# A change to a kernel

A Trainium2 kernel in Tile for eight cores. Each change is traced through the code before it is run; then its result is given, and at the end why.

## The inputs

From the reference program:

~~~python
D_MODEL = 1024
BATCH = 1
SEQ = 1024
DEPTH = 2
GRID_W = 64
N_EVEN = (DEPTH + 1) // 2
N_ODD = DEPTH // 2
EPS = 1e-6
DA_HEADS = 4
DA_HEAD_DIM = 64
DA_WIDTH = DA_HEADS * 2 * DA_HEAD_DIM
Q_BLOCK = 128
T5_BUCKETS = 32
T5_MAX_DIST = 128
LRU_WIDTH = D_MODEL // 2
LRU_BLOCKS = 8
LRU_BLOCK = LRU_WIDTH // LRU_BLOCKS
CONV_W = 4
CONV_PAD = (2, 1)
LRU_C = 8.0
EVEN_IN = 4 * DA_WIDTH + 2 * LRU_WIDTH
EVEN_MIX = DA_WIDTH + LRU_WIDTH
NA_HEADS = 16
NA_HEAD_DIM = 64
NA_WIDTH = NA_HEADS * NA_HEAD_DIM
NA_WIN_R = 8
NA_WIN_C = 16
ODD_IN = 4 * NA_WIDTH
kernel_name = "hybrid_diffattn_rglru_natten_encoder"
_drawn_inputs = setup_float32
def setup_float32(seed: int = 0) -> dict:
    key = jax.random.key(0)
    ks = jax.random.split(key, 24)
    f32 = jnp.float32
    D = D_MODEL
    nrm = lambda k, shape, s: jax.random.normal(k, shape, f32) * s
    a0 = jax.random.uniform(ks[16], (N_EVEN, 2, LRU_WIDTH), f32, 0.9, 0.999)
    p0 = a0 ** (1.0 / LRU_C)
    lru_lambda = jnp.log(p0) - jnp.log1p(-p0)
    return {
        "x": nrm(ks[0], (BATCH, SEQ, D), 1.0),
        "c": nrm(ks[1], (BATCH, D), 1.0),
        "ada_w": nrm(ks[2], (DEPTH, D, 3 * D), 0.5 * D ** -0.5),
        "ada_b": nrm(ks[3], (DEPTH, 3 * D), 0.01),
        "norm_g": 1.0 + nrm(ks[4], (DEPTH, D), 0.02),
        "final_g": 1.0 + nrm(ks[5], (D,), 0.02),
        "t5_table": nrm(ks[6], (DA_HEADS, T5_BUCKETS), 0.5),
        "even_w_in": nrm(ks[7], (N_EVEN, D, EVEN_IN), D ** -0.5),
        "even_w_out": nrm(ks[8], (N_EVEN, EVEN_MIX, D), EVEN_MIX ** -0.5),
        "da_lam": nrm(ks[9], (N_EVEN, 4, DA_HEAD_DIM), 0.1),
        "da_subln_g": 1.0 + nrm(ks[10], (N_EVEN, 2 * DA_HEAD_DIM), 0.02),
        "lru_conv_w": nrm(ks[11], (N_EVEN, CONV_W, LRU_WIDTH), CONV_W ** -0.5),
        "lru_conv_b": nrm(ks[12], (N_EVEN, LRU_WIDTH), 0.01),
        "lru_w_a": nrm(ks[13], (N_EVEN, 2, LRU_BLOCKS, LRU_BLOCK, LRU_BLOCK), LRU_BLOCK ** -0.5),
        "lru_b_a": nrm(ks[14], (N_EVEN, 2, LRU_WIDTH), 0.01),
        "lru_w_x": nrm(ks[15], (N_EVEN, 2, LRU_BLOCKS, LRU_BLOCK, LRU_BLOCK), LRU_BLOCK ** -0.5),
        "lru_b_x": nrm(ks[17], (N_EVEN, 2, LRU_WIDTH), 0.01),
        "lru_lambda": lru_lambda,
        "odd_w_in": nrm(ks[18], (N_ODD, D, ODD_IN), D ** -0.5),
        "odd_w_out": nrm(ks[19], (N_ODD, NA_WIDTH, D), NA_WIDTH ** -0.5),
        "na_rpb": nrm(ks[20], (N_ODD, NA_HEADS, 2 * NA_WIN_R - 1, 2 * NA_WIN_C - 1), 0.3),
    }
def setup_float32(seed=0):
    import zlib
    import numpy as np
    out = dict(_drawn_inputs(seed))
    spreads = {}
    factors = {'norm_g': 5.652,
     't5_table': 6.088,
     'da_lam': 8.0,
     'da_subln_g': 8.0,
     'lru_conv_b': 4.292,
     'lru_b_a': 8.0,
     'lru_b_x': 8.0,
     'na_rpb': 7.455}
    for name, (base, spread) in spreads.items():
        noise = np.random.default_rng([zlib.crc32(name.encode()), seed]).standard_normal(out[name].shape)
        drawn = base * np.exp(spread * noise) if base else spread * noise
        out[name] = __import__('jax').numpy.asarray(drawn.astype(out[name].dtype))
    for name, factor in factors.items():
        out[name] = (out[name] * factor).astype(out[name].dtype)
    return out
def setup_inputs():
    return {k: jnp.asarray(v).astype(jnp.bfloat16) for k, v in setup_float32(0).items()}
~~~

## The kernel

This version passes the check below.

~~~python
import numpy as np
import ml_dtypes
import concourse.bass as bass
from concourse import mybir
from concourse.libnrt import PhysicalAddress
from concourse.replica_groups import get_dma_mask_from_physical, logical_to_physical_core_id
BF = mybir.dt.bfloat16
HF = mybir.dt.float16
F32 = mybir.dt.float32
A = mybir.AluOpType
AF = mybir.ActivationFunctionType
X = mybir.AxisListType.X
ALL = ("core_a", "core_b", "hbm")
GROUPS = [list(range(8))]
EPS = 1e-6
NEG = -1.0e30
def input_shard_spec():
    return {
        "x": (None, ALL, None),
        "ada_w": (None, None, ALL),
        "ada_b": (None, ALL),
        "lru_conv_w": (None, None, ALL),
        "lru_conv_b": (None, ALL),
        "lru_w_a": (None, None, ALL, None, None),
        "lru_w_x": (None, None, ALL, None, None),
        "lru_b_a": (None, None, ALL),
        "lru_b_x": (None, None, ALL),
        "lru_lambda": (None, None, ALL),
    }
def _bucket(rel):
    nb, max_exact = 16, 8
    n = np.abs(rel)
    nf = np.maximum(n, 1).astype(np.float32)
    large = max_exact + (
        np.log(nf / np.float32(max_exact)) / np.float32(np.log(128 / max_exact)) * np.float32(nb - max_exact)
    ).astype(np.int32)
    large = np.minimum(large, nb - 1)
    return np.where(rel > 0, nb, 0) + np.where(n < max_exact, n, large)
def _constants():
    bf = ml_dtypes.bfloat16
    onehot = np.zeros((32, 2048), np.float32)
    rel = np.arange(2047) - 1023
    onehot[_bucket(rel), np.arange(2047)] = 1.0
    p = 127 - np.arange(128)
    rl, c = p // 16, p % 16
    masks = []
    for rh in range(2):
        r = 8 * rh + rl
        rs = np.clip(r - 4, 0, 8)
        kr = 4 * rh + np.arange(12)
        rok = (kr[None] >= rs[:, None]) & (kr[None] < rs[:, None] + 8)
        for cb, c0, w in ((0, 8, 24), (1, 0, 32), (3, 0, 24)):
            qc = 16 * cb + c
            st = np.clip(qc - 8, 0, 48)
            kc = 16 * cb - 8 + c0 + np.arange(w)
            cok = (kc[None] >= st[:, None]) & (kc[None] < st[:, None] + 16)
            masks.append(np.where(rok[:, :, None] & cok[:, None, :], 0.0, NEG).reshape(128, -1))
    ident = np.eye(128, dtype=np.float32)
    packed = np.concatenate([ident, ident[::-1]], axis=1)
    return onehot.astype(bf), packed.astype(np.float16), np.concatenate(masks, axis=1).astype(bf)
def kernel(tc, ins, outs):
    _body(tc, ins, outs, None)
def _body(tc, ins, outs, dbg):
    nc = tc.nc
    with (
        tc.sbuf_pool(name="sb", bufs=1) as sb,
        tc.sbuf_pool(name="wk", bufs=2) as wk,
        tc.psum_pool(name="ps", bufs=2) as ps,
        tc.tile_pool(name="dr", bufs=1, space=bass.MemoryType.DRAM) as dr,
    ):
        E = mybir.EngineType
        with tc.manual_schedule(engines={E.PE, E.Activation}):
            _emit(tc, nc, ins, outs, sb, wk, ps, dr, dbg or (lambda *a: None))
def _emit(tc, nc, ins, outs, sb, wk, ps, dr, dbg):
    oh_np, pk_np, mk_np = _constants()
    oh_d = nc.inline_tensor(oh_np, name="c_onehot")
    pk_d = nc.inline_tensor(pk_np, name="c_packed")
    mk_d = nc.inline_tensor(mk_np, name="c_masks")
    SYNC = mybir.DependencyInfo(mybir.DependencyClass.Sync, mybir.DependencyReason.DATA)
    def pp(shape, dt=F32, name="pp"):
        return ps.tile(shape, dt, name=name, tag="pp", bufs=2)
    def ps2(shape, dt=F32, name="S"):
        return ps.tile(shape, dt, name=name, tag="S", bufs=2)
    def ps1(shape, dt=F32, name="PT"):
        return ps.tile(shape, dt, name=name, tag="PT", bufs=2)
    def load(out, in_, gate=None, eng=None):
        d = (eng or nc.sync).dma_start(out=out, in_=in_)
        if gate is not None:
            tc.add_manual_dep(d.ins, gate.ins.name, SYNC)
        return d
    def warm(n):
        w = ps1([128, 512], name="warm")
        for _ in range(n):
            nc.tensor.matmul(w[:], lhsT=onesb[:], rhs=xrow[:, 0:512], start=True, stop=True)
    nc.scalar.preload_act_table_set("exp_and_others")
    xrow = sb.tile([128, 1024], BF, name="xrow")
    load(xrow[:], ins["x"][0])
    vra = sb.tile([30, 128], BF, name="vra")
    vrb = sb.tile([10, 128], BF, name="vrb")
    nc.vector.memset(vrb[:], 0.0)
    wab = sb.tile([128, 2, 128], BF, name="wab")
    nc.vector.memset(wab[:], 0.0)
    load(vra[0:8, :], ins["c"][0].rearrange("(r f) -> r f", f=128), eng=nc.scalar)
    pk = sb.tile([128, 256], HF, name="pk")
    load(pk[:], pk_d[:, :])
    ident = pk[:, 0:128]
    flip = pk[:, 128:256]
    ada0 = sb.tile([128, 8, 384], BF, name="ada0", tag="ada0")
    ada0_src = ins["ada_w"][0].rearrange("(k p) f -> p k f", p=128)
    load(ada0[:, 0:4], ada0_src[:, 0:4])
    load(vra[8:24, :], ins["norm_g"][:, :].rearrange("l (r f) -> (l r) f", f=128), eng=nc.scalar)
    load(ada0[:, 4:8], ada0_src[:, 4:8])
    load(vra[24:30, :], ins["ada_b"][:, :].rearrange("l (r f) -> (l r) f", f=128), eng=nc.scalar)
    dalam = sb.tile([128, 4, 64], BF, name="dalam")
    load(vrb[2:6, 0:64], ins["lru_conv_w"][0], eng=nc.gpsimd)
    for d in range(2):
        sl = slice(d * 64, (d + 1) * 64)
        load(vrb[1:2, sl], ins["lru_conv_b"][0:1, :], eng=nc.gpsimd)
    load(vrb[7:8, :], ins["lru_b_a"][0].rearrange("d c -> (d c)").unsqueeze(0), eng=nc.gpsimd)
    load(vrb[8:9, :], ins["lru_b_x"][0].rearrange("d c -> (d c)").unsqueeze(0), eng=nc.gpsimd)
    pid_sp = nc.sync.partition_id()
    h_sp = pid_sp // 2
    m_sp = pid_sp % 2
    W0 = sb.tile([128, 8, 640], BF, name="W0", tag="W0")
    win0 = ins["even_w_in"][0].rearrange("(k p) (j c) -> p k j c", p=128, c=512)
    def load_w0(j, gate=None):
        load(W0[:, :, j * 128:(j + 1) * 128], win0[:, :, j, bass.ds(h_sp * 128, 128)], gate)
    t5c = sb.tile([32, 1], BF, name="t5c")
    onehot = sb.tile([32, 2048], BF, name="onehot", tag="oh")
    load(t5c[:], ins["t5_table"][bass.ds(h_sp, 1), :].rearrange("o b -> b o"))
    load(onehot[:], oh_d[:, :])
    load_w0(1)
    load(W0[:, :, 512:576], win0[:, :, 4, bass.ds(pid_sp * 64, 64)])
    load(W0[:, :, 576:640], win0[:, :, 5, bass.ds(pid_sp * 64, 64)])
    mhalf = sb.tile([128, 8], F32, name="mhalf")
    nc.vector.memset(mhalf[:], -0.5)
    mone = sb.tile([128, 1], F32, name="mone")
    nc.vector.memset(mone[:], -1.0)
    ones = sb.tile([128, 128], HF, name="ones")
    nc.vector.memset(ones[:], 1.0)
    onesb = sb.tile([128, 128], BF, name="onesb")
    nc.vector.memset(onesb[:], 1.0)
    cst = sb.tile([128, 3], F32, name="cst")
    nc.vector.memset(cst[:, 0:1], 1.0)
    nc.vector.memset(cst[:, 1:2], float(np.log(0.25)))
    nc.vector.memset(cst[:, 2:3], EPS)
    xpad = sb.tile([64, 1027], HF, name="xpad")
    nc.vector.memset(xpad[:, 0:2], 0.0)
    nc.vector.memset(xpad[:, 1026:1027], 0.0)
    RP = 768
    rz = sb.tile([2, RP], BF, name="rz")
    nc.vector.memset(rz[:], 0.0)
    def rstd_col(ssq, n, cols, name):
        ms = wk.tile([128, cols], F32, name=name + "_ms", tag="rs_ms")
        nc.vector.tensor_scalar(ms[:], ssq, 1.0 / n, EPS, A.mult, A.add)
        r = wk.tile([128, cols], F32, name=name, tag="rs_r")
        nc.gpsimd.tensor_tensor(r[:], ms[:], mhalf[:, 0:cols], A.pow)
        return r
    junk = sb.tile([128, 1024], BF, name="junk")
    identb = sb.tile([128, 128], BF, name="identb")
    nc.vector.tensor_copy(identb[:], ident)
    ssq0 = wk.tile([128, 2], F32, name="ssq0")
    nc.scalar.activation(junk[:, 0:512], xrow[:, 0:512], AF.Square, accum_out=ssq0[:, 0:1])
    load(vrb[9:10, :], ins["lru_lambda"][0].rearrange("d c -> (d c)").unsqueeze(0), eng=nc.scalar)
    load(vrb[0:1, :], ins["da_subln_g"][0:1, :], eng=nc.scalar)
    load(dalam[:].rearrange("p a b -> p (a b)"),
         ins["da_lam"][:, :, :].rearrange("o a b -> o (a b)").to_broadcast([128, 256]), eng=nc.scalar)
    junk2 = sb.tile([128, 512], BF, name="junk2")
    nc.vector.tensor_tensor_reduce(junk2[:], xrow[:, 512:1024], xrow[:, 512:1024], 1.0, 0.0, A.mult, A.add,
                                   accum_out=ssq0[:, 1:2])
    sst = wk.tile([128, 1], F32, name="sst")
    nc.vector.tensor_tensor(sst[:], ssq0[:, 0:1], ssq0[:, 1:2], A.add)
    r0 = rstd_col(sst[:], 1024, 1, "rstd0")
    pv = pp([128, 30], BF, name="pv")
    nc.tensor.transpose(pv[:], vra[:], identb[0:30, 0:30])
    vc = sb.tile([128, 30], F32, name="vc")
    nc.vector.tensor_copy(vc[:], pv[:])
    th = wk.tile([128, 8], F32, name="th")
    nc.scalar.activation(th[:], vc[:, 0:8], AF.Tanh, scale=0.5)
    xh = sb.tile([128, 1024], HF, name="xh", tag="xh")
    for q in range(2):
        nc.vector.tensor_scalar(xh[:, q * 512:(q + 1) * 512], xrow[:, q * 512:(q + 1) * 512], r0[:], None, A.mult)
    cact = sb.tile([128, 8, 2], BF, name="cact")
    def c_act():
        nc.vector.scalar_tensor_tensor(th[:], th[:], 1.0, vc[:, 0:8], A.add, A.mult)
        nc.vector.tensor_scalar(th[:], th[:], 0.5, None, A.mult)
        nc.vector.tensor_copy(cact[:, :, 0], th[:])
        nc.vector.tensor_tensor(cact[:, :, 1], th[:], cact[:, :, 0], A.subtract)
    def mods_mm(l, ada):
        pm = (pp if l == 0 else ps1)([128, 3, 2], name="pm")
        for b in range(3):
            for k in range(8):
                nc.tensor.matmul(pm[:, b, :], lhsT=ada[:, k, b * 128:(b + 1) * 128], rhs=cact[:, k, :],
                                 start=(k == 0), stop=(k == 7))
        return pm
    def mods_sum(l, pm):
        mod = sb.tile([128, 3], F32, name=f"mod{l}")
        nc.vector.tensor_tensor(mod[:], pm[:, :, 0], vc[:, 24 + 3 * l:27 + 3 * l], A.add)
        nc.vector.tensor_tensor(mod[:], pm[:, :, 1], mod[:], A.add)
        return mod
    def amul_of(l, modall):
        mf = modall[:].rearrange("p a b -> p (a b)")
        amul = sb.tile([128, 8], F32, name=f"amul{l}")
        nc.vector.scalar_tensor_tensor(amul[:], mf[:, 8:16], 1.0, vc[:, 8 + 8 * l:16 + 8 * l], A.add, A.mult)
        return mf, amul
    hs0 = sb.tile([128, 2, 8, 64], HF, name="hs0", tag="hs")
    hT = sb.tile([128, 2, 8, 512], HF, name="hT", tag="hbuf")
    modall0 = sb.tile([128, 8, 3], F32, name="modall0")
    with tc.collective(replica_groups=GROUPS, shared_outs=[hT[:], modall0[:]], sems=3) as cc:
        xps = []
        for q in range(2):
            xp = pp([128, 4, 128], HF, name="xhT")
            for k in range(4):
                kk = 4 * q + k
                nc.tensor.transpose(xp[:, k, :], xh[:, kk * 128:(kk + 1) * 128], ident)
            xps.append(xp)
        for c in range(2):
            for q in range(2):
                dst = hs0[:, c, 4 * q:4 * q + 4, :].rearrange("p k (r t) -> p k r t", r=2)
                src = xps[q][:].rearrange("p k (r c t) -> p c k r t", r=2, c=2)[:, c]
                if q == 0:
                    sent = nc.vector.tensor_copy(dst, src)
                else:
                    nc.scalar.copy(dst, src)
        c_act()
        def bc(c):
            return cc.remote_dma_broadcast_einops(hT[:, c], hs0[:, c].rearrange("p k t -> p (k t)"), remote_sem=cc.sems[c],
                                                  repeat="R p f -> S p R f")
        incs = [bc(0)]
        mod0 = mods_sum(0, mods_mm(0, ada0))
        inc2 = cc.remote_dma_broadcast_einops(modall0[:], mod0[:], remote_sem=cc.sems[2], repeat="R p f -> S p R f")
        incs.append(bc(1))
        cc.wait_inc(cc.sems[0], incs[0], acquire=[hT[:, 0]])
        cc.wait_inc(cc.sems[2], inc2, acquire=[modall0[:]])
        cc.wait_inc(cc.sems[1], incs[1], acquire=[hT[:, 1]])
    load_w0(0, sent)
    load_w0(3, sent)
    for d in range(2):
        sl = slice(d * 64, (d + 1) * 64)
        load(wab[sl, 0, sl], ins["lru_w_a"][0, d, 0])
        load(wab[sl, 1, sl], ins["lru_w_x"][0, d, 0])
    pvb = ps1([128, 10], BF, name="pvb")
    nc.tensor.transpose(pvb[:], vrb[:], identb[0:10, 0:10])
    vb = sb.tile([128, 10], F32, name="vb")
    nc.vector.tensor_copy(vb[:], pvb[:])
    ls = wk.tile([128, 2], F32, name="ls")
    for d in range(2):
        nc.vector.tensor_tensor_reduce(junk[:, 0:64], dalam[:, 2 * d, :], dalam[:, 2 * d + 1, :], 1.0, 0.0, A.mult, A.add,
                                       accum_out=ls[:, d:d + 1])
    hb = sb.tile([128, 2], F32, name="hb")
    nc.vector.tensor_scalar(hb[:], vb[:, 7:9], 0.5, None, A.mult)
    subl = sb.tile([128, 1], F32, name="subl")
    nc.vector.tensor_scalar(subl[:], vb[:, 0:1], 0.4, None, A.mult)
    dw = sb.tile([64, 4, 64], HF, name="dw")
    for j in range(4):
        nc.vector.tensor_scalar(dw[:, j, :], ident[0:64, 0:64], vb[0:64, 2 + j:3 + j], None, A.mult)
    nc.scalar.preload_act_table_set("natural_log_exp_and_others")
    le = wk.tile([128, 2], F32, name="le")
    nc.scalar.activation(le[:], ls[:], AF.Exp)
    spa = wk.tile([128, 1], F32, name="spa")
    nc.vector.tensor_scalar(spa[:], vb[:, 9:10], -1.0, None, A.mult)
    nc.vector.tensor_tensor(spa[:], spa[:], vb[:, 9:10], A.min)
    spt = wk.tile([128, 1], F32, name="spt")
    nc.scalar.activation(spt[:], spa[:], AF.Exp)
    spl = wk.tile([128, 1], F32, name="spl")
    nc.scalar.activation(spl[:], spt[:], AF.Ln, bias=cst[:, 0:1])
    nc.scalar.preload_act_table_set("exp_and_others")
    neglam = sb.tile([128, 1], F32, name="neglam")
    nc.vector.scalar_tensor_tensor(neglam[:], le[:, 1:2], -0.2, le[:, 0:1], A.add, A.subtract)
    spm = wk.tile([128, 1], F32, name="spm")
    nc.vector.tensor_scalar(spm[:], vb[:, 9:10], 0.0, None, A.min)
    sp4 = sb.tile([128, 2], F32, name="sp4")
    nc.vector.tensor_tensor(spl[:], spl[:], spm[:], A.subtract)
    nc.vector.tensor_scalar(sp4[:, 0:1], spl[:], -4.0, None, A.mult)
    nc.vector.tensor_scalar(sp4[:, 1:2], spl[:], -8.0, None, A.mult)
    pt5 = ps1([128, 16], name="pt5")
    for q in range(16):
        nc.tensor.matmul(pt5[:, q:q + 1], lhsT=onehot[:, q::16], rhs=t5c[:], start=True, stop=True)
    trow = sb.tile([128, 16], BF, name="trow")
    nc.vector.tensor_copy(trow[:], pt5[:])
    td = dr.tile([1, 2112], BF, name="td")
    load(td[0:1, bass.ds(m_sp * 64, 2048)].rearrange("o (p q) -> (o p) q", q=16), trow[:])
    xTp = ps2([128, 8, 128], BF, name="xTp")
    for k in range(8):
        nc.tensor.transpose(xTp[:, k, :], xrow[:, k * 128:(k + 1) * 128], identb[:])
    xT = sb.tile([128, 8, 128], BF, name="xT")
    nc.scalar.copy(xT[:], xTp[:])
    warm(8)
    mf0, amul0 = amul_of(0, modall0)
    aff = []
    def affine(c):
        for k in range(8):
            t = hT[:, c, :, k * 64:(k + 1) * 64]
            aff.append(nc.vector.tensor_scalar(t, t, amul0[:, k:k + 1], mf0[:, k:k + 1], A.mult, A.add))
    def proj(c, wsl, tag=pp):
        p = tag([128, 512], name="pj")
        for k in range(8):
            nc.tensor.matmul(p[:].rearrange("p (r t) -> p r t", t=64), lhsT=W0[:, k, wsl],
                             rhs=hT[:, c, :, k * 64:(k + 1) * 64], start=(k == 0), stop=(k == 7))
        return p
    pid_pe = nc.tensor.partition_id()
    m_pe = pid_pe % 2
    hTm = hT[:].rearrange("p c r (k m t) -> p c r k m t", m=2, t=32)
    def proj_m(c, wsl, tag=pp):
        p = tag([128, 256], name="pj")
        for k in range(8):
            nc.tensor.matmul(p[:].rearrange("p (r t) -> p r t", t=32), lhsT=W0[:, k, wsl],
                             rhs=hTm[:, c, :, k, bass.ds(m_pe, 1), :], start=(k == 0), stop=(k == 7))
        return p
    kT = sb.tile([128, 16, 2, 32], HF, name="kT")
    vT = sb.tile([128, 16, 2, 32], HF, name="vT")
    qT = sb.tile([128, 4, 128], HF, name="qT")
    sga = sb.tile([128, 512], HF, name="sga")
    tga = sb.tile([128, 512], F32, name="tga", tag="tga")
    sgb = sb.tile([128, 16, 2, 32], HF, name="sgb")
    tgb = sb.tile([128, 16, 2, 32], F32, name="tgb", tag="ta")
    def proj_k(c):
        p = proj(c, slice(128, 256))
        nc.scalar.copy(kT[:, :, c, :], p[:].rearrange("p (r t) -> p r t", t=32))
    pvs = {}
    def proj_v(c):
        pvs[c] = proj(c, slice(256, 384))
    def proj_vc(c):
        nc.vector.tensor_copy(vT[:, :, c, :], pvs[c][:].rearrange("p (r t) -> p r t", t=32))
    def proj_q(c):
        p = proj_m(c, slice(0, 128))
        nc.vector.tensor_scalar(qT[:, 2 * c:2 * c + 2, ::-1], p[:].rearrange("p (b i) -> p b i", i=128), 0.125, None, A.mult)
    def proj_ga(c):
        sl = slice(c * 256, (c + 1) * 256)
        p = proj_m(c, slice(384, 512))
        nc.scalar.activation(tga[:, sl], p[:], AF.Tanh, scale=0.5)
        nc.vector.scalar_tensor_tensor(sga[:, sl], tga[:, sl], 1.0, p[:], A.add, A.mult)
    def proj_xg(c):
        p = proj(c, slice(512, 640))
        pr = p[:].rearrange("p (r t) -> p r t", t=32)
        nc.vector.tensor_copy(xpad[:, 2:1026].rearrange("p (r c t) -> p r c t", c=2, t=32)[:, :, c, :], pr[0:64])
        nc.scalar.activation(tgb[64:128, :, c, :], pr[64:128], AF.Tanh, scale=0.5)
        nc.vector.scalar_tensor_tensor(sgb[64:128, :, c, :], tgb[64:128, :, c, :], 1.0, pr[64:128], A.add, A.mult)
    st = {}
    def att_S(b):
        tiles = []
        for mm in range(2):
            S = ps2([128, 1024])
            lo, hi = mm * 64, (mm + 1) * 64
            for n in range(2):
                nc.tensor.matmul(S[:, n * 512:(n + 1) * 512], lhsT=qT[lo:hi, b, :],
                                 rhs=kT[lo:hi].rearrange("p a b c -> p (a b c)")[:, n * 512:(n + 1) * 512],
                                 start=True, stop=True)
            tiles.append(S)
        st[b] = dict(S=tiles, nS=[], nmx=[], P=[], sm=[], D=[])
    def att_ttr(b, mm):
        nS = wk.tile([128, 1024], F32, name="nS", tag="nS")
        nmx = wk.tile([128, 1], F32, name="nmx", tag="nmx", bufs=6)
        x0 = 544 - 512 * (b % 2) - 32 * (b // 2)
        nc.vector.tensor_tensor_reduce(nS[:], st[b]["S"][mm][:], G[:, x0:x0 + 1024], -1.0, 3.0e38, A.add, A.min,
                                       accum_out=nmx[:])
        st[b]["nS"].append(nS)
        st[b]["nmx"].append(nmx)
    def att_exp(b, mm):
        P = wk.tile([128, 1024], HF, name="P", tag="P", bufs=4)
        sm = wk.tile([128, 1], F32, name="sm", tag="sm", bufs=6)
        nc.scalar.activation(P[:], st[b]["nS"][mm][:], AF.Exp, bias=st[b]["nmx"][mm][:], scale=-1.0, accum_out=sm[:])
        st[b]["P"].append(P)
        st[b]["sm"].append(sm)
    def att_D(b, mm, eng=None):
        eng = eng or nc.vector
        rr = wk.tile([128, 1], F32, name="rr", tag="rr", bufs=6)
        nc.vector.reciprocal(rr[:], st[b]["sm"][mm][:])
        D = wk.tile([128, 128], HF, name="D", tag="D", bufs=6)
        if mm == 0:
            eng.tensor_scalar(D[:], flip, rr[:], None, A.mult)
        else:
            eng.tensor_scalar(D[:], flip, rr[:], neglam[:], A.mult, A.mult)
        st[b]["D"].append(D)
    def att_PT(b):
        st[b]["pt"] = []
        for q in range(2):
            pt = ps1([128, 4, 128], name="pt")
            for j in range(4):
                kb = 4 * q + j
                for mm in range(2):
                    nc.tensor.matmul(pt[:, j, :], lhsT=st[b]["P"][mm][:, kb * 128:(kb + 1) * 128], rhs=st[b]["D"][mm][:],
                                     start=(mm == 0), stop=(mm == 1))
            st[b]["pt"].append(pt)
        st[b]["PT"] = wk.tile([128, 8, 128], HF, name="PTs", tag="PTs", bufs=4)
    def att_PTc(b, q, copy):
        copy(st[b]["PT"][:, 4 * q:4 * q + 4, :], st[b]["pt"][q][:])
    def att_AV(b):
        O = pp([128, 128], name="O")
        for kb in range(8):
            nc.tensor.matmul(O[:], lhsT=st[b]["PT"][:, kb, :], rhs=V[:, kb, :], start=(kb == 0), stop=(kb == 7))
        st[b]["O"] = O
    def att_norm(b):
        O = st[b]["O"]
        osq = wk.tile([128, 128], F32, name="osq")
        oss = wk.tile([128, 1], F32, name="oss")
        nc.scalar.activation(osq[:], O[:], AF.Square, accum_out=oss[:])
        nc.scalar.activation(oss[:], oss[:], AF.Ln, bias=cst[:, 2:3], scale=1.0 / 128)
        nc.scalar.activation(oss[:], oss[:], AF.Exp, scale=-0.5)
        On = wk.tile([128, 128], HF, name="On")
        nc.scalar.mul(On[:], O[:], oss[:])
        st[b]["On"] = On
    def att_out(b):
        OT = ps1([128, 128], HF, name="OT")
        nc.tensor.transpose(OT[:], st[b]["On"][:], ident)
        c, g = b // 2, b % 2
        nc.vector.scalar_tensor_tensor(asends[c][:, 4 * g:4 * g + 4, :].rearrange("p a b -> p (a b)"), OT[:], subl[:],
                                       sga[:, b * 128:(b + 1) * 128], A.mult, A.mult)
    asends = [sb.tile([128, 8, 32], HF, name=f"asend{c}") for c in range(2)]
    G = sb.tile([128, 1568], BF, name="G")
    load(rz[:, 132:132 + 465], ins["na_rpb"][0].rearrange("h a b -> h (a b)")[bass.ds(pid_sp * 2, 2), :])
    rpd = dr.tile([2, RP], BF, name="rpd")
    load(rpd[:], rz[:], eng=nc.gpsimd)
    affine(0)
    wo1h = []
    def load_wo1(q, t, gate):
        w = sb.tile([128, 4, 1024], BF, name=f"wo1{q}", tag=t)
        load(w[:], ins["odd_w_out"][0, q * 512:(q + 1) * 512, :].rearrange("(r p) f -> p r f", p=128), gate)
        wo1h.append(w)
    load_wo1(1, "wo1b", aff[0])
    for j in range(4):
        load(G[32 * j:32 * (j + 1), :], bass.AP(td[:].tensor, 64 + 128 * j, [[1, 32], [1, 1568]]))
    proj_k(0)
    proj_xg(0)
    proj_q(0)
    proj_ga(0)
    affine(1)
    gate = aff[8]
    load_w0(2, gate)
    ada1 = sb.tile([128, 8, 384], BF, name="ada1", tag="ada1")
    load(ada1[:], ins["ada_w"][1].rearrange("(k p) f -> p k f", p=128), gate)
    wo0b = sb.tile([128, 4, 1024], BF, name="wo0b", tag="wo0b")
    wb_src = ins["even_w_out"][0, 512:1024, :].rearrange("(r two p) f -> two p r f", p=64, two=2)
    load(wo0b[64:128], wb_src[0], gate)
    load(wo0b[0:64], wb_src[1], gate)
    wo0a = sb.tile([128, 4, 1024], BF, name="wo0a", tag="ada0")
    load(wo0a[:], ins["even_w_out"][0, 0:512, :].rearrange("(h p) f -> p h f", p=128), gate)
    G1 = sb.tile([128, 2, 500], BF, name="G1")
    mk = sb.tile([128, 1920], BF, name="mk", tag="oh")
    load(mk[:], mk_d[:, :], gate)
    fgb = sb.tile([128, 512], BF, name="fgb")
    for n in range(2):
        load(fgb[64 * n:64 * n + 64, :], ins["final_g"][512 * n:512 * n + 512].unsqueeze(0).to_broadcast([64, 512]), gate)
    for rl in range(8):
        load(G1[16 * rl:16 * rl + 16], bass.AP(rpd[:].tensor, 31 * rl, [[1, 16], [RP, 2], [1, 500]]), eng=nc.gpsimd)
    proj_xg(1)
    proj_k(1)
    xc = sb.tile([128, 1024], HF, name="xc")
    for n in range(2):
        p = ps1([128, 512], name="pcv")
        for j in range(4):
            nc.tensor.matmul(p[0:64, :], lhsT=dw[:, j, :], rhs=xpad[:, n * 512 + j:n * 512 + j + 512],
                             start=(j == 0), stop=(j == 3))
            s0 = 1023 - n * 512 + j
            src = xpad[:, s0 - 511:s0 + 1]
            rev = bass.AP(src.tensor, src.offset + 511, [src.ap[0], [-1, 512]])
            nc.tensor.matmul(p[64:128, :], lhsT=dw[:, j, :], rhs=rev, start=(j == 0), stop=(j == 3))
        nc.scalar.activation(xc[:, n * 512:(n + 1) * 512], p[:], AF.Identity, bias=vb[:, 1:2])
    proj_q(1)
    att_S(0)
    att_ttr(0, 0)
    att_ttr(0, 1)
    ta = sb.tile([128, 1024], F32, name="ta", tag="ta")
    tx = sb.tile([128, 1024], F32, name="tx", tag="tx")
    for n in range(2):
        sl = slice(n * 512, (n + 1) * 512)
        p = ps1([128, 512], name="pz")
        nc.tensor.matmul(p[:], lhsT=wab[:, 0, :], rhs=xc[:, sl], start=True, stop=True)
        nc.scalar.activation(ta[:, sl], p[:], AF.Tanh, bias=hb[:, 0:1], scale=0.5)
        p = ps1([128, 512], name="pz")
        nc.tensor.matmul(p[:], lhsT=wab[:, 1, :], rhs=xc[:, sl], start=True, stop=True)
        nc.scalar.activation(tx[:, sl], p[:], AF.Tanh, bias=hb[:, 1:2], scale=0.5)
    proj_ga(1)
    bj = sb.tile([128, 6], F32, name="bj")
    q1 = sb.tile([128, 4, 256], HF, name="q1")
    k1 = sb.tile([128, 16, 2, 32], HF, name="k1")
    v1 = sb.tile([128, 16, 2, 32], HF, name="v1")
    sg1 = sb.tile([128, 16, 2, 32], HF, name="sg1")
    tg1 = sb.tile([128, 16, 2, 32], HF, name="tg1", tag="tx")
    def proj1(c, j, mid=None):
        p = pp([128, 512], name="pj1")
        for k in range(8):
            if k == 4 and mid is not None:
                mid()
            nc.tensor.matmul(p[:].rearrange("p (r t) -> p r t", t=64), lhsT=W1[:, k, j, :],
                             rhs=h1[:, c, :, k * 64:(k + 1) * 64], start=(k == 0), stop=(k == 7))
        pr = p[:].rearrange("p (r t) -> p r t", t=32)
        if j == 0:
            q1b = q1[:]
            q1r = bass.AP(q1b.tensor, q1b.offset + 512 * c + 255, [q1b.ap[0], [-16, 16], [256, 2], [-1, 16]])
            nc.scalar.activation(q1r, pr.rearrange("p r (b t) -> p r b t", t=16), AF.Identity, bias=bj[:, 4:5], scale=0.125)
        elif j == 1:
            nc.scalar.activation(k1[:, :, c, :], pr, AF.Identity, bias=bj[:, 1:2])
        elif j == 2 and c == 0:
            nc.vector.tensor_scalar(v1[:, :, c, :], pr, bj[:, 2:3], None, A.add)
        elif j == 2:
            nc.scalar.activation(v1[:, :, c, :], pr, AF.Identity, bias=bj[:, 2:3])
        else:
            zgs[c] = wk.tile([128, 16, 32], HF, name="zg", bufs=1)
            if c == 0:
                nc.vector.tensor_scalar(zgs[c][:], pr, bj[:, 3:4], None, A.add)
            else:
                nc.scalar.activation(zgs[c][:], pr, AF.Identity, bias=bj[:, 3:4])
            nc.scalar.activation(tg1[:, :, c, :], zgs[c][:], AF.Tanh, scale=0.5)
    k1g = k1[:].rearrange("p r c t -> p r (c t)")
    v1g = v1[:].rearrange("p r c t -> p r (c t)")
    sg1g = sg1[:].rearrange("p r c t -> p r (c t)")
    zgs = {}
    def na_sg(c):
        nc.vector.scalar_tensor_tensor(sg1[:, :, c, :], tg1[:, :, c, :], 1.0, zgs[c][:], A.add, A.mult)
    def lru_tail():
        for n in range(2):
            p = pp([128, 512], name="ph")
            nc.tensor.matmul(p[64:128, :], lhsT=ident[:, 0:64], rhs=hh[:, n * 512:(n + 1) * 512], start=True, stop=False)
            s0 = 1023 - n * 512
            src = hh[:, s0 - 511:s0 + 1]
            rev = bass.AP(src.tensor, src.offset + 511, [src.ap[0], [-1, 512]])
            nc.tensor.matmul(p[64:128, :], lhsT=ident[:, 64:128], rhs=rev, start=False, stop=True)
            nc.vector.tensor_tensor(bsend[64:128, n * 512:(n + 1) * 512], p[64:128, :],
                                    sgb[64:128].rearrange("p a b c -> p (a b c)")[:, n * 512:(n + 1) * 512], A.mult)
    att_S(1)
    pm1 = mods_mm(1, ada1)
    aa = sb.tile([128, 1024], F32, name="aa", tag="aa")
    a2 = sb.tile([128, 1024], F32, name="a2", tag="sq")
    uu = sb.tile([128, 1024], F32, name="uu", tag="uu")
    mu = sb.tile([128, 1024], F32, name="mu", tag="mu")
    hh = sb.tile([128, 1024], HF, name="hh")
    V = sb.tile([128, 8, 128], HF, name="V")
    vTf = vT[:].rearrange("p a b c -> p (a b c)")
    bsend = sb.tile([128, 1024], HF, name="bsend")
    mixb = sb.tile([128, 8, 128], HF, name="mixb")
    mixas = [sb.tile([128, 8, 32], HF, name=f"mixa{c}") for c in range(2)]
    modall1 = sb.tile([128, 8, 3], F32, name="modall1")
    mixc = sb.tile([128, 4, 128], HF, name="mixc")
    W1 = sb.tile([128, 8, 4, 128], BF, name="W1", tag="ada1")
    win1 = ins["odd_w_in"][0].rearrange("(k p) (j c) -> p k j c", p=128, c=1024)
    x1T = sb.tile([128, 2, 8, 64], F32, name="x1T", tag="sq")
    x1b = sb.tile([128, 2, 8, 64], HF, name="x1b", tag="xh")
    hs1 = sb.tile([128, 2, 8, 64], HF, name="hs1", tag="hs")
    h1 = sb.tile([128, 2, 8, 512], HF, name="h1", tag="hbuf")
    wo1 = []
    Bm = [[[None] * 3 for _ in range(2)] for _ in range(2)]
    def mask(hh_, rh, ty):
        c0, w = ((8, 24), (0, 32), (0, 24))[ty]
        mo = rh * 960 + (0, 288, 672)[ty]
        bt = sb.tile([128, 12, w], BF, name=f"bm{hh_}{rh}{ty}")
        y0 = 124 - 124 * rh + c0
        src = G1[:, hh_, y0:y0 + 372 - 31 + w]
        src = bass.AP(src.tensor, src.offset, [src.ap[0], [31, 12], [1, w]])
        nc.vector.tensor_tensor(bt[:], src, mk[:, mo:mo + 12 * w].rearrange("p (a b) -> p a b", b=w), A.add)
        Bm[hh_][rh][ty] = bt
    dg = sb.tile([128, 8, 128], HF, name="dg", tag="xh2")
    gb = sb.tile([128, 1024], BF, name="gb")
    def gate1():
        p = ps2([128, 2, 512], name="pg")
        for n in range(2):
            nc.tensor.matmul(p[:, n], lhsT=ones[:], rhs=dg[:, 4 * n:4 * n + 4, :].rearrange("p a b -> p (a b)"),
                             start=True, stop=True)
        nc.scalar.copy(gb[:], p[:].rearrange("p a b -> p (a b)"))
    mid = tc.manual_schedule(engines={mybir.EngineType.DVE})
    mid.__enter__()
    midp = tc.manual_schedule(engines={mybir.EngineType.Pool})
    midp.__enter__()
    for j in (1, 0, 2, 3):
        load(W1[:, :, j, :], win1[:, :, j, bass.ds(pid_sp * 128, 128)])
    nc.gpsimd.tensor_scalar(tx[:], tx[:], 1.0, None, A.add)
    nc.gpsimd.tensor_tensor(uu[:], tx[:], xc[:], A.mult)
    att_ttr(1, 0)
    att_ttr(1, 1)
    att_exp(0, 0)
    att_exp(0, 1)
    nc.scalar.activation(aa[:], ta[:], AF.Exp, bias=sp4[:, 0:1], scale=sp4[:, 0:1])
    nc.gpsimd.tensor_tensor(a2[:], aa[:], aa[:], A.mult)
    att_D(0, 0)
    att_D(0, 1)
    mod1 = mods_sum(1, pm1)
    proj_v(0)
    att_S(2)
    proj_vc(0)
    att_exp(1, 0)
    att_PT(0)
    proj_v(1)
    att_D(1, 0)
    att_ttr(2, 0)
    att_exp(1, 1)
    att_D(1, 1)
    att_PTc(0, 0, nc.scalar.copy)
    att_PTc(0, 1, nc.vector.tensor_copy)
    nc.scalar.preload_act_table_set("natural_log_exp_and_others")
    nc.scalar.activation(mu[:], a2[:], AF.Ln, bias=cst[:, 0:1], scale=-0.9999999)
    proj_vc(1)
    att_ttr(2, 1)
    vp = pp([128, 8, 128], HF, name="vp")
    for r in range(8):
        nc.tensor.transpose(vp[:, r, :], vTf[:, r * 128:(r + 1) * 128], ident)
    nc.vector.tensor_copy(V[:], vp[:])
    att_PT(1)
    att_PTc(1, 1, nc.vector.tensor_copy)
    for sl, eng in ((slice(512, 1024), nc.gpsimd), (slice(0, 512), nc.vector)):
        nc.scalar.activation(mu[:, sl], mu[:, sl], AF.Exp, bias=cst[:, 1:2], scale=0.5)
        eng.tensor_tensor(uu[:, sl], uu[:, sl], mu[:, sl], A.mult)
    att_PTc(1, 0, nc.scalar.copy)
    nc.vector.tensor_tensor_scan(hh[:], aa[:], uu[:], 0.0, A.mult, A.add)
    att_AV(0)
    att_S(3)
    att_AV(1)
    att_norm(0)
    att_norm(1)
    att_exp(2, 0)
    att_exp(2, 1)
    warm(6)
    with tc.collective(replica_groups=GROUPS, shared_outs=[mixb[64:128], mixas[0][:], mixas[1][:], modall1[:], h1[:]],
                       sems=6) as cc:
        inc2 = cc.remote_dma_broadcast_einops(modall1[:], mod1[:], remote_sem=cc.sems[3], repeat="R p f -> S p R f")
        cc.wait_inc(cc.sems[3], inc2, acquire=[modall1[:]])
        mixcv = mixc[:].rearrange("p r (a c t) -> p r c a t", a=2, c=2)
        def send_a(c):
            i = cc.remote_dma_broadcast_einops(mixas[c][:], asends[c][:], remote_sem=cc.sems[1 + c], rearrange="R p S f -> S p R f")
            cc.wait_inc(cc.sems[1 + c], i, acquire=[mixas[c][:]])
        ys = {}
        def l0_mm(c, part):
            first = c not in ys
            if first:
                yt = ps2([128, 2, 512], name="yT")
                ys[c] = [yt[:, q, 0:256].rearrange("p (b t) -> p b t", t=64) for q in range(2)]
            for blk in range(8):
                y = ys[c][blk // 4][:, blk % 4, :]
                for h in range(4):
                    flags = dict(start=first and blk % 4 == 0 and h == 0, stop=not first and h == 3, skip_group_check=True)
                    if part == 0:
                        nc.tensor.matmul(y.rearrange("p (a t) -> p a t", a=2), lhsT=wo0b[:, h, blk * 128:(blk + 1) * 128],
                                         rhs=mixcv[:, h, c], **flags)
                    else:
                        nc.tensor.matmul(y, lhsT=wo0a[:, h, blk * 128:(blk + 1) * 128],
                                         rhs=mixas[c][:, 2 * h:2 * h + 2, :].rearrange("p a b -> p (a b)"), **flags)
        def l0_x1(c):
            for blk in range(8):
                y = ys[c][blk // 4][:, blk % 4, :]
                nc.vector.scalar_tensor_tensor(x1T[:, c, blk, :].rearrange("p (a t) -> p a t", a=2),
                                               y.rearrange("p (a t) -> p a t", a=2), mf0[:, 16 + blk:17 + blk],
                                               xT[:, blk, :].rearrange("p (a c t) -> p c a t", a=2, c=2)[:, c], A.mult, A.add)
        sqss = {}
        xas = {}
        def l0_sq(c):
            sqss[c] = wk.tile([128, 8, 64], BF, name="sqs")
            for q in range(2):
                nc.scalar.activation(sqss[c][:, 4 * q:4 * q + 4], x1T[:, c, 4 * q:4 * q + 4], AF.Square)
        def l0_xa(c):
            xas[c] = wk.tile([128, 8, 64], F32, name="xa", bufs=1)
            for k in range(8):
                nc.vector.tensor_scalar(xas[c][:, k], x1T[:, c, k, :], amul1[:, k:k + 1], None, A.mult)
        psss = {}
        def l0_pss(c):
            psss[c] = pp([128, 64], name="pss")
            for blk in range(8):
                nc.tensor.matmul(psss[c][:], lhsT=onesb[:], rhs=sqss[c][:, blk, :], start=(blk == 0), stop=(blk == 7))
        def l0_fin(c):
            pss = psss[c]
            rb = wk.tile([128, 64], F32, name="rb")
            nc.scalar.activation(rb[:], pss[:], AF.Ln, bias=cst[:, 2:3], scale=1.0 / 1024)
            nc.scalar.activation(rb[:], rb[:], AF.Exp, scale=-0.5)
            last = nc.vector.tensor_tensor(hs1[:, c], xas[c][:], rb[:].unsqueeze(1).to_broadcast([128, 8, 64]), A.mult)
            i = cc.remote_dma_broadcast_einops(h1[:, c], hs1[:, c].rearrange("p k t -> p (k t)"), remote_sem=cc.sems[4 + c],
                                               repeat="R p f -> S p R f")
            cc.wait_inc(cc.sems[4 + c], i, acquire=[h1[:, c]])
            return last
        att_out(0)
        att_out(1)
        send_a(0)
        att_D(2, 0, nc.gpsimd)
        lru_tail()
        inc = cc.remote_dma_broadcast_einops(mixb[64:128], bsend[64:128].rearrange("p (s f) -> p s f", s=8),
                                             remote_sem=cc.sems[0], rearrange="R p S f -> S p R f")
        cc.wait_inc(cc.sems[0], inc, acquire=[mixb[64:128]])
        att_D(2, 1, nc.gpsimd)
        mb_src = mixb[64:128].rearrange("p (r two) f -> p two r f", two=2)
        load(mixc[0:64], mb_src[:, 1])
        nc.gpsimd.tensor_copy(mixc[64:128], mb_src[:, 0])
        att_ttr(3, 0)
        att_ttr(3, 1)
        warm(5)
        att_exp(3, 0)
        att_PT(2)
        att_exp(3, 1)
        att_PTc(2, 0, nc.scalar.copy)
        att_PTc(2, 1, nc.vector.tensor_copy)
        att_D(3, 0)
        att_D(3, 1)
        load_wo1(0, "W0", None)
        def fold(r, eng=nc.vector):
            eng.tensor_tensor(wo1[r], wo1[r], gb[:], A.mult)
        wo1 = [wo1h[1 - r // 4][:, r % 4, :] for r in range(8)]
        mf1, amul1 = amul_of(1, modall1)
        sh1 = sb.tile([128, 8, 2], HF, name="sh1")
        nc.vector.tensor_copy(sh1[:, :, 0], mf1[:, 0:8])
        nc.vector.tensor_tensor(sh1[:, :, 1], mf1[:, 0:8], sh1[:, :, 0], A.subtract)
        for k in range(8):
            nc.gpsimd.tensor_scalar(dg[:, k, :], ident, mf1[:, 16 + k:17 + k], None, A.mult)
        mask(0, 0, 0)
        mask(1, 0, 0)
        l0_mm(0, 1)
        l0_mm(0, 0)
        l0_x1(0)
        att_AV(2)
        att_norm(2)
        att_PT(3)
        l0_sq(0)
        att_PTc(3, 0, nc.scalar.copy)
        att_PTc(3, 1, nc.vector.tensor_copy)
        l0_xa(0)
        l0_pss(0)
        fin0 = l0_fin(0)
        att_out(2)
        att_AV(3)
        att_norm(3)
        pb = ps1([128, 4, 2], name="pb")
        for j in range(4):
            for k in range(8):
                nc.tensor.matmul(pb[:, j, :], lhsT=W1[:, k, j, :], rhs=sh1[:, k, :], start=(k == 0), stop=(k == 7))
        gate1()
        nc.vector.tensor_copy(bj[:, 0:4], pb[:, :, 0])
        nc.vector.tensor_tensor(bj[:, 0:4], pb[:, :, 1], bj[:, 0:4], A.add)
        nc.vector.tensor_scalar(bj[:, 4:5], bj[:, 0:1], 0.125, None, A.mult)
        nc.vector.tensor_scalar(bj[:, 5:6], bj[:, 3:4], 0.5, None, A.mult)
        l0_mm(1, 0)
        mask(0, 1, 0)
        mask(1, 1, 0)
        att_out(3)
        send_a(1)
        warm(4)
        fold(6, nc.gpsimd)
        fold(7, nc.gpsimd)
        for rh in range(2):
            mask(0, rh, 1)
            mask(1, rh, 1)
        fold(0)
        l0_mm(1, 1)
        l0_x1(1)
        l0_sq(1)
        l0_xa(1)
        proj1(0, 1)
        l0_pss(1)
        fin = l0_fin(1)
        for c in range(2):
            nc.gpsimd.tensor_copy(x1b[:, c], x1T[:, c])
    midp.__exit__(None, None, None)
    nc.scalar.preload_act_table_set("exp_and_others")
    dbg("q1", q1[:])
    wins = [(0, 24), (8, 32), (24, 32), (40, 24)]
    tiles = [(rh, cb) for cb in range(4) for rh in range(2)]
    nsends = [sb.tile([128, 16, 32], HF, name=f"nsend{c}") for c in range(2)]
    V1 = sb.tile([128, 16, 128], HF, name="V1", tag="aa")
    s1 = {}
    def na_S(i):
        rh, cb = tiles[i]
        w0, w = wins[cb]
        S = ps2([128, 2, 512], name="S1")
        for hd in range(2):
            lo, hi = hd * 64, (hd + 1) * 64
            nc.tensor.matmul(S[:, hd, 0:12 * w], lhsT=q1[lo:hi, cb, (1 - rh) * 128:(2 - rh) * 128],
                             rhs=k1g[lo:hi, 4 * rh:4 * rh + 12, w0:w0 + w], start=True, stop=True)
        s1[i] = dict(S=S, P=[], D=[])
    def na_ttr(i):
        rh, cb = tiles[i]
        n = 12 * wins[cb][1]
        ty = (0, 1, 1, 2)[cb]
        S = s1[i]["S"]
        nS = wk.tile([128, 2, 384], F32, name="nS1", tag="nS")
        P = wk.tile([128, 2, 384], HF, name="P1", tag="P", bufs=4)
        s1[i]["sm"] = []
        for hd in range(2):
            nmx = wk.tile([128, 1], F32, name="nmx1", tag="nmx", bufs=6)
            nc.vector.tensor_tensor_reduce(nS[:, hd, 0:n], S[:, hd, 0:n], Bm[hd][rh][ty][:].rearrange("p a b -> p (a b)"),
                                           -1.0, 3.0e38, A.add, A.min, accum_out=nmx[:])
            sm = wk.tile([128, 1], F32, name="sm1", tag="sm", bufs=6)
            nc.scalar.activation(P[:, hd, 0:n], nS[:, hd, 0:n], AF.Exp, bias=nmx[:], scale=-1.0, accum_out=sm[:])
            s1[i]["P"].append(P[:, hd])
            s1[i]["sm"].append(sm)
    def na_D(i):
        for hd in range(2):
            D = wk.tile([128, 128], HF, name="D1", tag="D", bufs=6)
            rr = wk.tile([128, 1], F32, name="rr1", tag="rr", bufs=6)
            if i >= 5:
                nc.vector.reciprocal(rr[:], s1[i]["sm"][hd][:])
                nc.vector.tensor_scalar(D[:], flip, rr[:], 0.5, A.mult, A.mult)
                s1[i]["D"].append(D)
                continue
            nc.gpsimd.tensor_tensor(rr[:], s1[i]["sm"][hd][:], mone[:], A.pow)
            nc.gpsimd.tensor_scalar(D[:], flip, rr[:], 0.5, A.mult, A.mult)
            s1[i]["D"].append(D)
    def na_PT(i):
        rh, cb = tiles[i]
        ck = 4 * wins[cb][1]
        s1[i]["PT"] = []
        for hd in range(2):
            pt = ps1([128, 3, 128], name="pt1")
            for j in range(3):
                nc.tensor.matmul(pt[0:ck, j, :], lhsT=s1[i]["P"][hd][:, j * ck:(j + 1) * ck], rhs=s1[i]["D"][hd][:],
                                 start=True, stop=True)
            PT = wk.tile([128, 3, 128], HF, name="PT1", tag="PTs", bufs=4)
            if hd == 0:
                nc.scalar.copy(PT[0:ck], pt[0:ck])
            else:
                nc.vector.tensor_copy(PT[0:ck], pt[0:ck])
            s1[i]["PT"].append(PT)
    def na_AV(i):
        rh, cb = tiles[i]
        ck = 4 * wins[cb][1]
        O = pp([128, 128], name="O1")
        for hd in range(2):
            lo, hi = hd * 64, (hd + 1) * 64
            for j in range(3):
                nc.tensor.matmul(O[lo:hi, :], lhsT=V1[0:ck, cb * 4 + rh + j, lo:hi], rhs=s1[i]["PT"][hd][0:ck, j, :],
                                 start=(j == 0), stop=(j == 2))
        cc0 = 16 * (cb % 2)
        nc.vector.tensor_tensor(nsends[cb // 2][:, 8 * rh:8 * rh + 8, cc0:cc0 + 16], O[:].rearrange("p (r c) -> p r c", c=16),
                                sg1g[:, 8 * rh:8 * rh + 8, 16 * cb:16 * cb + 16], A.mult)
    vws = {}
    def v_cp(cb):
        w0, w = wins[cb]
        vws[cb] = sb.tile([128, 16, w], HF, name=f"vw{cb}")
        nc.vector.tensor_copy(vws[cb][:], v1g[:, :, w0:w0 + w])
    def v_tr(cb):
        w = wins[cb][1]
        vps = pp([128, 4, 128], HF, name="vps")
        for rg in range(4):
            nc.tensor.transpose(vps[0:4 * w, rg, :], vws[cb][:, 4 * rg:4 * rg + 4, :].rearrange("p a b -> p (a b)"), ident)
        nc.scalar.copy(V1[0:4 * w, cb * 4:cb * 4 + 4, :], vps[0:4 * w])
    for r in range(1, 5):
        fold(r)
    pair = sb.tile([128, 128], F32, name="pair")
    for n in range(2):
        nc.vector.tensor_tensor(pair[:, 64 * n:64 * n + 64], ident[:, 0:64], ident[:, 64:128], A.add)
    mixns = [sb.tile([128, 8, 64], HF, name=f"mixn{c}") for c in range(2)]
    everys = [sb.tile([128, 8, 512], BF, name=f"every{c}", tag=("ada0", "wo0b")[c]) for c in range(2)]
    obs = [sb.tile([128, 512], BF, name=f"ob{c}") for c in range(2)]
    ov = outs[0][0].rearrange("(r a c t) (n f) -> c n a t r f", r=8, a=2, c=2, n=2)
    with tc.collective(replica_groups=GROUPS, shared_outs=[mixns[0][:], mixns[1][:], everys[0][:], everys[1][:]], sems=4) as cc:
        def send_n(c):
            i = cc.remote_dma_broadcast_einops(mixns[c][:], nsends[c][:].rearrange("p (s a) c -> p s (a c)", s=8),
                                               remote_sem=cc.sems[c], rearrange="R p S f -> S p R f")
            cc.wait_inc(cc.sems[c], i, acquire=[mixns[c][:]])
        def out_res(c, p2):
            for n in range(2):
                for j in range(4):
                    nc.tensor.matmul(p2[64 * n:64 * n + 64, j * 128:(j + 1) * 128], lhsT=x1b[:, c, 4 * n + j, :], rhs=ident,
                                     start=(j == 0), stop=False, skip_group_check=True)
        def out_mm(c, p2, rs):
            for r in rs:
                for n in range(2):
                    nc.tensor.matmul(p2[64 * n:64 * n + 64, :], lhsT=mixns[c][:, r, :], rhs=wo1[r][:, n * 512:(n + 1) * 512],
                                     start=False, stop=(r == 7), skip_group_check=True)
        def out_norm(c, p2):
            fs = wk.tile([128, 1], F32, name="fs")
            nc.scalar.activation(junk[:, 0:512], p2[:], AF.Square, accum_out=fs[:])
            pf = ps1([128, 1], name="pf")
            nc.tensor.matmul(pf[:], lhsT=pair[:], rhs=fs[:], start=True, stop=True)
            rf = wk.tile([128, 1], F32, name="rf")
            nc.scalar.activation(rf[:], pf[:], AF.Ln, bias=cst[:, 2:3], scale=1.0 / 1024)
            nc.scalar.activation(rf[:], rf[:], AF.Exp, scale=-0.5)
            nc.vector.scalar_tensor_tensor(obs[c][:], p2[:], rf[:], fgb[:], A.mult, A.mult)
        def gather():
            for arm in tc.SwitchCoreId([mybir.EngineType.Pool]):
                base = arm.logical - arm.logical % 8
                phys = [logical_to_physical_core_id(base + r, arm.node_id_4) for r in range(8)]
                masks = [get_dma_mask_from_physical(p, phys[0]) for p in phys]
                to = PhysicalAddress.from_phys(phys[0], node_id=arm.node_id_4)
                r = arm.logical % 8
                for c in range(2):
                    cc.remote_dma(everys[c][:, r, :], obs[c][:], remote_sem=cc.sems[2 + c], pid=to.pnc, routing_id=to.rid,
                                  dma_engine_mask=masks[r])
                if r == 0:
                    for c in range(2):
                        cc.wait_inc(cc.sems[2 + c], sum(bin(m).count("1") for m in masks), acquire=[everys[c][:]])
        def store(c):
            with tc.If(pid_sp == 0):
                for q in range(4):
                    n, a = q // 2, q % 2
                    nc.sync.dma_start(out=ov[c, n, a], in_=everys[c][32 * q:32 * q + 32])
        def tile_pair(i):
            na_S(i)
            na_ttr(i)
            na_S(i + 1)
            na_ttr(i + 1)
        def one_tile(i):
            na_S(i)
            na_ttr(i)
        proj1(0, 0)
        proj1(0, 2, lambda: tile_pair(0))
        na_D(0)
        v_cp(0)
        na_D(1)
        for r in range(4):
            mask(r % 2, r // 2, 2)
        fold(5)
        proj1(1, 1)
        proj1(1, 0)
        na_PT(0)
        na_PT(1)
        v_tr(0)
        tile_pair(2)
        proj1(0, 3)
        na_D(2)
        proj1(1, 2, lambda: one_tile(4))
        na_D(3)
        na_sg(0)
        na_PT(2)
        one_tile(5)
        na_AV(0)
        na_AV(1)
        na_D(4)
        na_PT(3)
        for cb in range(1, 4):
            v_cp(cb)
        one_tile(6)
        proj1(1, 3)
        na_D(5)
        one_tile(7)
        v_tr(1)
        v_tr(2)
        na_PT(4)
        na_sg(1)
        na_D(6)
        na_AV(2)
        v_tr(3)
        na_AV(3)
        send_n(0)
        na_PT(5)
        na_D(7)
        na_AV(4)
        p2s = [ps2([128, 512], name="p2")]
        out_res(0, p2s[0])
        na_AV(5)
        na_PT(6)
        out_mm(0, p2s[0], range(0, 2))
        na_PT(7)
        nc.scalar.preload_act_table_set("natural_log_exp_and_others")
        na_AV(6)
        out_mm(0, p2s[0], range(2, 3))
        na_AV(7)
        send_n(1)
        out_mm(0, p2s[0], range(3, 8))
        p2s.append(ps2([128, 512], name="p2"))
        out_res(1, p2s[1])
        warm(3)
        out_norm(0, p2s[0])
        out_mm(1, p2s[1], range(8))
        out_norm(1, p2s[1])
        gather()
        store(0)
        store(1)
        for c in range(2):
            dbg(f"nsend{c}", nsends[c][:])
    mid.__exit__(None, None, None)
~~~

## The check

Each version is built for the chip and then run in the instruction-level simulator with its race detector on. The run must end, and the outputs must be finite and agree with the reference within bounds. A version can fail by a data race, a semaphore race, a deadlock, NaN or inf, wrong values, a read of memory that it has not written, or a refusal by the build. The simulator fills memory that was never written with NaN and refuses most reads of bytes that still belong to an earlier tile. Tile gives a tile its slot at its first write; tiles of one tag take their slots in the order in which the code first writes them, while other ready work may be reordered; a deadlock over slots is found when the kernel is built.

## Change 1, to the kernel above

~~~diff
--- before.py
+++ after.py
@@ -382,7 +382,7 @@
                     nc.tensor.matmul(pt[:, j, :], lhsT=st[b]["P"][mm][:, kb * 128:(kb + 1) * 128], rhs=st[b]["D"][mm][:],
                                      start=(mm == 0), stop=(mm == 1))
             st[b]["pt"].append(pt)
-        st[b]["PT"] = wk.tile([128, 8, 128], HF, name="PTs", tag="PTs", bufs=4)
+        st[b]["PT"] = wk.tile([128, 8, 128], HF, name="PTs", tag="PTs", bufs=6)
     def att_PTc(b, q, copy):
         copy(st[b]["PT"][:, 4 * q:4 * q + 4, :], st[b]["pt"][q][:])
     def att_AV(b):
@@ -651,7 +651,7 @@
                 nc.vector.tensor_scalar(xas[c][:, k], x1T[:, c, k, :], amul1[:, k:k + 1], None, A.mult)
         psss = {}
         def l0_pss(c):
-            psss[c] = pp([128, 64], name="pss")
+            psss[c] = (ps1 if c else pp)([128, 64], name="pss")
             for blk in range(8):
                 nc.tensor.matmul(psss[c][:], lhsT=onesb[:], rhs=sqss[c][:, blk, :], start=(blk == 0), stop=(blk == 7))
         def l0_fin(c):
@@ -797,7 +797,7 @@
             for j in range(3):
                 nc.tensor.matmul(pt[0:ck, j, :], lhsT=s1[i]["P"][hd][:, j * ck:(j + 1) * ck], rhs=s1[i]["D"][hd][:],
                                  start=True, stop=True)
-            PT = wk.tile([128, 3, 128], HF, name="PT1", tag="PTs", bufs=4)
+            PT = wk.tile([128, 3, 128], HF, name="PT1", tag="PTs", bufs=6)
             if hd == 0:
                 nc.scalar.copy(PT[0:ck], pt[0:ck])
             else:
@@ -896,36 +896,37 @@
         proj1(1, 1)
         proj1(1, 0)
         na_PT(0)
+        tile_pair(2)
         na_PT(1)
         v_tr(0)
-        tile_pair(2)
         proj1(0, 3)
         na_D(2)
         proj1(1, 2, lambda: one_tile(4))
         na_D(3)
         na_sg(0)
         na_PT(2)
+        for cb in range(1, 4):
+            v_cp(cb)
         one_tile(5)
+        na_S(6)
+        proj1(1, 3)
+        na_D(4)
+        na_ttr(6)
+        na_PT(3)
+        v_tr(1)
+        v_tr(2)
+        na_D(5)
+        one_tile(7)
         na_AV(0)
         na_AV(1)
-        na_D(4)
-        na_PT(3)
-        for cb in range(1, 4):
-            v_cp(cb)
-        one_tile(6)
-        proj1(1, 3)
-        na_D(5)
-        one_tile(7)
-        v_tr(1)
-        v_tr(2)
         na_PT(4)
-        na_sg(1)
-        na_D(6)
+        v_tr(3)
         na_AV(2)
-        v_tr(3)
         na_AV(3)
         send_n(0)
+        na_D(6)
         na_PT(5)
+        na_sg(1)
         na_D(7)
         na_AV(4)
         p2s = [ps2([128, 512], name="p2")]
~~~

### Trace

1. Hunks in order.
 - `att_PT`: tag "PTs" goes from `bufs=4` to 6.
 - `l0_pss`: for c=1 the tile moves from PSUM tag "pp" to tag "PT".
 - `na_PT`: tag "PTs" goes to `bufs=6`.
 - Main sequence: `tile_pair(2)` moves before `na_PT(1)`. The `v_cp(1..3)` calls move before `one_tile(5)`. Tile 6 is split into `na_S(6)` and `na_ttr(6)` around `proj1(1, 3)`. `na_PT(3)`, `v_tr(1)`, `v_tr(2)`, `na_D(5)` and `one_tile(7)` now precede `na_AV(0)`. `na_D(6)` and `na_sg(1)` move later. The tags touched include S, P, sm, nmx, D, PTs, PT, pp and zg.

2. Space. A "PTs" slot is max(8·128·2, 3·128·2) = 2048 B, so the growth is 4096 B. Tiles of pool `sb` sum to about 167100 B. Pool `wk` is about 38900 B with the growth: nS 8192, P 8192, PTs 12288, D 1536, the rest about 8700. The total is about 206000 B against the about 208 KiB the Trainium skill's SBUF page gives as usable. It fits with over 5 KiB left.

3. `psss[1]` in tag "PT": [128, 64] F32 is 256 B, within one bank. PSUM has pp 2 + S 4 + PT 2 = 8 banks, unchanged. The PT tiles before it are `warm(4)`, which has no reader, and `OT` of `att_out(3)`, read by an earlier DVE instruction. `l0_fin(1)` reads `psss[1]` on ACT, before any later PT tile needs the slot. Closed by `nc.scalar.activation(rb[:], pss[:], AF.Ln, ...)`.

4. Does `tile_pair(2)` read ready data? Tiles 2 and 3 have cb=1, window columns 8..39, so they need k1 with c=1 and q1[:, 1]. `proj1(1, 1)` and `proj1(0, 0)` come before. The masks are of type 1, made before the collective. P holds tiles 0–3, exactly 4 slots. sm holds 4 of 6 after `na_D(1)`. Closed.

5. The split of tile 6. `S1` of tile 6 takes the slot of tile 4, read by `na_ttr(4)` inside `proj1(1, 2, ...)`. P for tile 6 takes tile 2's slot, released by `na_PT(2)`. `zgs[1]` (`bufs=1`) needs `zgs[0]` released, which `na_sg(0)` does earlier. `v_cp(1..3)` follow `proj1(1, 2)`, which writes v1 with c=1. All close.

6. "PTs" by hand. Each `na_PT(i)` allocates two tiles, released only by `na_AV(i)`, which reads `s1[i]["PT"][hd]`.
 - `na_PT(0)`: 2 live.
 - `na_PT(1)`: 4 live.
 - `na_PT(2)`: 6 live, full.
 - `na_PT(3)`: wants tiles 7 and 8, while `na_AV(0)` is written later.
 
 Question: can PE reach `na_AV(0)` while ACT is held at `nc.scalar.copy(PT[0:ck], pt[0:ck])` of `na_PT(3)`?

7. The before version also over-asked: with 4 slots, `na_PT(2)` wanted the 5th before `na_AV(0)`. PE then had only `na_S(5)` ahead, whose S slot was free. The O tile took a pp slot last used by `proj1(0, 3)`, evacuated earlier by DVE and ACT reads. So PE ran ahead and freed the slot, and over-asking alone is no proof of a stall.

8. After the change, PE's order after `na_PT(3)`'s matmuls is `v_tr(1)`, `v_tr(2)`, `na_S(7)`, `na_AV(0)`. PE, ACT and DVE are under `manual_schedule`, so none may overtake within its queue.
 - `v_tr(1)` takes pp slot A. The tile before last, from `proj1(1, 2)`, has been read.
 - `v_tr(2)` takes pp slot B, held by `proj1(1, 3)`, whose ACT read precedes the blocked copy.
 - `na_S(7)` takes tile 5's S slot, read by `na_ttr(5)`.
 - `na_AV(0)` does `O = pp([128, 128], name="O1")`. It needs slot A, which `vps` of `v_tr(1)` still holds.

9. Slot A is freed by `nc.scalar.copy(V1[0:4 * w, ...], vps[0:4 * w])`, an ACT instruction after `na_PT(3)`'s hd=0 copy. That copy needs the "PTs" slot of tile 0 hd=0, whose last reader is the hd=0 matmul group of `na_AV(0)`. The loop is: ACT copy of PT(3) → `na_AV(0)` on PE → pp slot of `v_tr(1)` → ACT copy of `v_tr(1)` → ACT copy of PT(3). No earlier release exists, because no `na_AV` precedes `na_PT(3)`. DVE and Pool cannot break it.

10. Remaining places. D peaks at tiles 3, 4, 5 = 6 of 6 slots or fewer. `send_n(0)` still follows `na_AV(0..3)`. `na_sg(1)` precedes `na_AV(4)`, the first to read sg1 columns 32 and up. No other fault appears.

11. Forecast: the cycle over "PTs" and "pp" slots rests on fixed engine orders and is met on every schedule, while the build places slots. Nothing else ranks ahead of it, space included.

Verdict before the run: it deadlocks (chance of passing: 4 in 100).

### Result

The version deadlocked.

~~~text
concourse.bass_interp.DeadlockException: Deadlock detected!
Tile O1_1525 (needed by I-1526, InstMatmult from kernel.py::813) is waiting for a slot of tag 'pp' of pool 'ps' (bufs=2); all of that tag's slots are held by vps_1492, vps_1498.
Tile PT1_1484 (needed by I-1485, InstTensorCopy from kernel.py::802) is waiting for a slot of tag 'PTs' of pool 'wk' (bufs=6); all of that tag's slots are held by PT1_1312, PT1_1318, PT1_1350, PT1_1356, PT1_1420, PT1_1426.
If the tiles on a line above must be live at the same time, raise bufs= for their tag or give some of them another tag.
Core 0, ins I-1491, InstTensorCopy from kernel.py::804 deadlocked waiting for instruction I-1485, InstTensorCopy from kernel.py::802 to start in instruction I-1491
Core 0, ins I-1497, InstTensorCopy from kernel.py::828 deadlocked waiting for instruction I-1485, InstTensorCopy from kernel.py::802 to start in instruction I-1497
Core 0, ins I-1503, InstTensorCopy from kernel.py::828 deadlocked waiting for instruction I-1497, InstTensorCopy from kernel.py::828 to start in instruction I-1503
Core 0, ins I-1506, InstReciprocal from kernel.py::784 deadlocked waiting for instruction I-1491, InstTensorCopy from kernel.py::804 to start in instruction I-1506
Core 0, ins I-1507, InstTensorScalarPtr from kernel.py::785 deadlocked waiting for instruction I-1506, InstReciprocal from kernel.py::784 to complete in instruction I-1507
Core 0, ins I-1510, InstReciprocal from kernel.py::784 deadlocked waiting for instruction I-1506, InstReciprocal from kernel.py::784 to start in instruction I-1510
Core 0, ins I-1510, InstReciprocal from kernel.py::784 deadlocked waiting for instruction I-1507, InstTensorScalarPtr from kernel.py::785 to start in instruction I-1510
Core 0, ins I-1511, InstTensorScalarPtr from kernel.py::785 deadlocked waiting for instruction I-1510, InstReciprocal from kernel.py::784 to complete in instruction I-1511
[cut]
~~~

## Trying a fix

Steps 6 to 9 found this fault: `O1_1525` is the tile of `na_AV(0)`, `vps_1492` and `vps_1498` those of `v_tr(1)` and `v_tr(2)`, `PT1_1484` the hd=0 tile of `na_PT(3)`, and its six holders belong to `na_PT(0..2)`. `na_AV(0)` must precede `na_PT(3)`.

~~~diff
--- before.py
+++ after.py
@@ -913,4 +913,5 @@
         na_D(4)
         na_ttr(6)
+        na_AV(0)
         na_PT(3)
         v_tr(1)
@@ -918,5 +919,4 @@
         na_D(5)
         one_tile(7)
-        na_AV(0)
         na_AV(1)
         na_PT(4)
~~~

`na_AV(0)` has V1 from `v_tr(0)` and sg1 from `na_sg(0)`, and its pp slot comes from `proj1(1, 2)`. It frees two PTs slots for `na_PT(3)`; `na_AV(1)` and `na_AV(2)` free those of `na_PT(4)` and `na_PT(5)`. Live counts stay at most 6 for PTs, 4 for P and 6 for D. No bytes are added. The remaining risk is the space total, about 206000 of about 212,800 B, or a hidden ordering fault. Chance of passing: 88 in 100.

The patched version passed the check.

The pass confirms that writing `na_AV(0)` ahead of `na_PT(3)` cures the fault; the patched version was not run on a chip. It gives up one part of the change: `na_AV(0)` stands again ahead of `na_PT(3)`, `v_tr(1)`, `v_tr(2)`, `na_D(5)` and `one_tile(7)`, as in the kernel above. Those calls still stand ahead of `na_AV(1)`, and the rest of the change is kept. "`na_AV(0)` must precede `na_PT(3)`" is too strong: by the code, two more "PTs" slots, or both `v_tr` calls after `na_AV(0)`, would also break the loop. No other place needs the same move.

## Why change 1 failed

The deciding rule is that a tile waits until a slot of its tag is released, while PE and ACT keep their written order under `manual_schedule`. A release that stands behind a second wait, which only the stalled engine can end, never comes. The first half is the settled slot rule and the second is in the code. Before the change, `na_AV(0)` stood ahead of `na_PT(3)`, `v_tr(1)` and `v_tr(2)`, so its "pp" slot did not depend on an ACT copy behind the stalled one.

On a chip. The build stops while the instructions are being ordered, so no program exists and nothing reaches a chip.

The trace in hindsight. The forecast was right, by the reported cause. Steps 6, 8 and 9 decided it.

Step 7 says of the slot of `proj1(0, 3)` that it was "evacuated earlier by DVE and ACT reads". For c=0 only `nc.vector.tensor_scalar(zgs[c][:], pr, ...)` reads it; the ACT Tanh reads `zgs`.

Step 10 says "D peaks at tiles 3, 4, 5 = 6 of 6 slots or fewer". In written order `na_PT(3)` precedes `na_D(5)`, so tiles 3, 4 and 5 are not live together and the peak is 4. The bound of 6 holds.

Step 4 says "P holds tiles 0–3, exactly 4 slots". `na_PT(0)` is written before `tile_pair(2)` and releases tile 0's P, so tiles 1, 2 and 3 hold 3 of the 4 slots there. The step's conclusion stands.

Step 2's totals rest on sums not shown. The patched version keeps the same `bufs=6` and passes, so the space, the `psss` move and the remaining reordering hold together in this check; no run tested any of them alone.

To carry over. When a reordering moves producers ahead of the consumers that release their slots, count the tiles live at each allocation per tag, then follow the in-order engine queues to see whether the releasing instruction, or one ahead of it in its queue, waits for something that comes only behind the stalled one. Here that was a slot of another tag.
